# Two-layer trunk: retention with convolution, sparse attention, and routed experts

A Trainium2 kernel in Tile, and a series of changes to it. Each change is traced through the code, then its result is given.

The kernel runs two layers over 256 tokens of width 2048: `even`, `moe(0)`, `odd`, `moe(1)` and `final`, called in that order by `build`. `plan` lists the weight chunks of the main path in order of use, `pump` loads the chunks into pages of one 21-slot tag under `ringmax` and `self.free`, and `take` hands them out strictly in list order. `dense` splits each half or quarter of a weight chunk into a rounded float32r part and a remainder (`split`) and multiplies both on the TensorEngine, while ScalarE, VectorE and GPSIMD evacuate, normalise and subtract. `moe` works through sixteen experts in eight pairs, gathering tokens by one-hot matmuls, and `last_down` finishes expert 15 one block of 512 columns at a time. In layer 0 it also splits the first weight chunk of `odd` ahead of time into `self.early`; semaphores and slots are ordered by the framework from the tile accesses.

## The inputs

The reference program's inputs, by name, type and shape:

~~~text
x: float32 [1, 256, 2048]
even_w_in: float32 [1, 2048, 6144]
even_ret_gn_g: float32 [1, 1024]
even_conv_w: float32 [1, 31, 1024]
even_conv_b: float32 [1, 1024]
even_conv_ln_g: float32 [1, 1024]
even_conv_ln_b: float32 [1, 1024]
even_w_out: float32 [1, 2048, 2048]
odd_w_in: float32 [1, 2048, 4176]
odd_w_out: float32 [1, 2048, 2048]
mix_ln_g: float32 [2, 2048]
mix_ln_b: float32 [2, 2048]
moe_w_gu: float32 [2, 16, 2048, 1024]
moe_w_down: float32 [2, 16, 512, 2048]
ffn_ln_g: float32 [2, 2048]
ffn_ln_b: float32 [2, 2048]
router_w: float32 [2048, 16]
router_b: float32 [16]
~~~

## The kernel

This version passes the check below. Parts that the changes do not touch are left out, as marked.

~~~python
import math
from collections import deque
from contextlib import ExitStack
import numpy as np
import concourse.bass as bass
import concourse.tile as tile
from concourse import mybir
from concourse.bass import ds
F32 = mybir.dt.float32
F32R = mybir.dt.float32r
I32 = mybir.dt.int32
BF16 = mybir.dt.bfloat16
AF = mybir.ActivationFunctionType
ALU = mybir.AluOpType
AX = mybir.AxisListType
PSUM = bass.MemoryType.PSUM
P = 128
D = 2048
S = 256
KT = D // P
FF = 512
NE = 16
CAP = 64
ALPHA = 4.0 ** 0.25
EPS = 1e-5
NEG = -3.0e38
TAPS = 31
C_ID, C_IOTA, C_TRI, C_SEL, C_KW, C_LOW, C_CAUS, C_N = 0, 128, 192, 320, 336, 352, 368, 496
R_COS, R_SIN, R_DEC, R_N = 0, 256, 512, 2048
O_COS, O_SIN, O_ICOS, O_ISIN, O_N = 0, 128, 256, 320, 384
# ... lines 31 to 45 left out
    def tab(half):
        inv = (f(10000.0) ** (-np.arange(half, dtype=f) / f(half))).astype(f)
        ang = (pos[:, None] * inv[None]).astype(f)
        lay = lambda a: a.astype(f).reshape(2, P, half).transpose(1, 0, 2).reshape(P, 2 * half)
        return lay(np.cos(ang)), lay(np.sin(ang))
# ... lines 51 to 64 left out
    def __init__(self, col, n, ops, done, korder=(0, 1, 2, 3), flip=False):
        self.col, self.n, self.ops, self.done, self.korder, self.flip = col, n, ops, done, korder, flip
        self.acc = None
class Trunk:
    NPG = 21
    def __init__(self, tc, a, out, dbg=None, upto=99):
        self.tc, self.nc, self.a, self.out, self.dbg, self.upto = tc, tc.nc, a, out, dbg or {}, upto
        self.st = ExitStack()
        self.tasks = deque()
        self.early = deque()
    def page(self, name, shape=None, dtype=F32):
        assert self.free > 0, name
        self.free -= 1
        return self.pages.tile(shape or [P, 2048], dtype, name=name, tag="pg", bufs=self.NPG)
    def drop(self, n=1):
        self.free += n
        self.pump()
    def plan(self):
        a = self.a
        ch = []
        def dense(w, cols, korders):
            for (c0, n), ko in zip(cols, korders):
                if n == 512:
                    for kc in ko:
                        ch.append((w[kc * 512:(kc + 1) * 512, c0:c0 + n].rearrange("(c p) n -> p c n", p=P), [P, 4, n]))
                else:
                    ch.append((w[:, c0:c0 + n].rearrange("(c p) n -> p c n", p=P), [P, 16, n]))
        def moe(layer):
            for e in range(NE):
                for k in range(8):
                    ch.append((a["moe_w_gu"][layer, e, k * 256:(k + 1) * 256, :].rearrange("(c p) n -> p c n", p=P), [P, 2, 1024]))
                for k in range(4):
                    if e < NE - 1:
                        ch.append((a["moe_w_down"][layer, e, k * P:(k + 1) * P, :].rearrange("(c p) n -> p c n", p=P), [P, 1, 2048]))
                    else:
                        ch.append((a["moe_w_down"][layer, e, :, k * 512:(k + 1) * 512].rearrange("(c p) n -> p c n", p=P), [P, 4, 512]))
        std, cf = (0, 1, 2, 3), (2, 3, 0, 1)
        self.ecols = [4096, 5120, 4608, 5632, 0, 512, 1024, 1536, 2048, 2560, 3072, 3584]
# ... lines 103 to 115 left out
    def pump(self):
        while self.next < len(self.chunks) and self.ring < self.ringmax and self.free > 0:
            src, shape = self.chunks[self.next]
            t = self.page(f"w{self.next}", shape)
            self.nc.sync.dma_start(t, src)
            self.got[self.next] = t
            self.ring += 1
            self.next += 1
    def rings(self, n):
        self.ringmax = n
        self.pump()
    def take(self):
        if self.use >= self.next:
            self.pump()
        i = self.use
        self.use += 1
        return i, self.got[i]
    def done_chunk(self, i):
        del self.got[i]
        self.ring -= 1
        self.drop()
    def psum(self, name):
        return self.pps.tile([P, 512], F32, name=name, tag="ps", bufs=4)
    def bank(self, name):
        return self.pac.tile([P, 512], F32, name=name, tag="acc", bufs=4)
    def dump(self, name, ap):
        if name in self.dbg:
            self.nc.gpsimd.dma_start(self.dbg[name], ap)
    def bg(self, budget):
        paused = []
        while self.tasks and budget > 0:
            g = self.tasks.popleft()
            while True:
# ... lines 149 to 152 left out
                if c < 0:
                    paused.append(g)
                    break
                budget -= c
                if budget <= 0:
                    paused.append(g)
                    break
        self.tasks.extendleft(reversed(paused))
    def flush(self):
        while self.tasks:
            self.bg(1e9)
    def units(self, groups):
        us = []
        for g in groups:
            if g.n == 512:
                n = 0
                for kc in g.korder:
                    for s in range(2):
                        us.append(dict(g=g, k=kc * 4 + s * 2, first=n == 0, last=n == 7, sub=s, nsub=2, w=2))
                        n += 1
            else:
                for s in range(4):
                    us.append(dict(g=g, k=s * 4, first=s == 0, last=s == 3, sub=s, nsub=4, w=4))
        return us
    def split(self, u, eng=None):
        nc = self.nc
        g = u["g"]
        if self.early and eng is None:
            u["sp"] = self.early.popleft()["sp"]
            return
        if u["sub"] == 0:
            self.cur = self.take()
        i, t = self.cur
        w = u["w"]
        sp = self.page("sp", [P, 2, w, g.n], F32R)
        src = t[:, u["sub"] * w:(u["sub"] + 1) * w, :]
        nc.scalar.activation(sp[:, 0], src, AF.Copy)
        self.nsplit += 1
        eng = eng or (nc.gpsimd if self.nsplit % 3 == 0 and self.pool_split else nc.vector)
        eng.tensor_tensor(sp[:, 1], src, sp[:, 0].bitcast(F32), ALU.subtract)
        u["sp"] = sp
        if u["sub"] == u["nsub"] - 1:
            self.done_chunk(i)
    def mm(self, u):
# ... lines 197 to 200 left out
        if u["first"]:
            g.acc = [self.bank("acc") for _ in range(1 if g.flip else 2)]
        w = u["w"]
        at = lambda x, k: x[k // 8][:, k % 8, :]
        order = [(kk, t) for t in range(2) for kk in range(w)] if u["last"] else [(kk, t) for kk in range(w) for t in range(2)]
        if g.flip:
            order = [(kk, 0) for kk in range(w)]
        for kk, t in order:
# ... lines 209 to 211 left out
            if g.flip:
# ... lines 213 to 215 left out
                nc.tensor.matmul(ac, wl, xh, start=False, stop=en)
            else:
                ac = g.acc[t]
                x = slice(t * P, (t + 1) * P)
# ... lines 220 to 223 left out
    def dense(self, groups, hooks=None, budget=1.3, ahead=2):
# ... lines 225 to 227 left out
        for i, u in enumerate(us):
            for f in hooks.get(("pre", i), ()):
                f()
            while n < min(len(us), i + ahead + 1):
                self.split(us[n])
                n += 1
            self.mm(u)
# ... lines 235 to 239 left out
    def setup(self):
# ... lines 241 to 243 left out
        self.base = st.enter_context(tc.tile_pool(name="base", bufs=1))
        self.pages = st.enter_context(tc.tile_pool(name="pages", bufs=1))
        self.free = self.NPG
        self.pac = st.enter_context(tc.tile_pool(name="pac", bufs=1, space=PSUM))
        self.pps = st.enter_context(tc.tile_pool(name="pps", bufs=1, space=PSUM))
        st.enter_context(tc.manual_schedule())
        b = self.base
        self.cst = b.tile([P, C_N], F32, name="cst")
# ... lines 252 to 268 left out
        self.vecs = b.tile([P, P], F32, name="vecs")
        self.tri = b.tile([P, P], BF16, name="tri")
        self.ones = b.tile([P, P], BF16, name="ones")
        nc.gpsimd.memset(self.ones, 1.0)
        nc.gpsimd.tensor_copy(self.tri, self.cst[:, C_TRI:C_TRI + P])
        self.neghalf = b.tile([P, 4], F32, name="neghalf")
        nc.gpsimd.memset(self.neghalf, -0.5)
        self.rw = b.tile([P, KT, 32], F32, name="rw")
        nc.gpsimd.memset(self.rw, 0.0)
        self.rb = b.tile([P, 16], F32, name="rb")
        self.stats = b.tile([P, 2, 4, 6], F32, name="stats")
        self.mv = b.tile([P, 2, 2], F32, name="mv")
        self.rs = b.tile([P, 4], F32, name="rs")
        self.tiny = b.tile([P, 1], F32, name="tiny")
    def table(self, func):
        self.nc.scalar.activation(self.tiny, self.neghalf[:, 0:1], func)
    def load_small(self):
        nc, a = self.nc, self.a
        q = nc.scalar
        cw = self.actp.tile([TAPS, 1024], F32, name="cwrow", tag="t4", bufs=3)
        q.dma_start(cw, a["even_conv_w"][0])
        cv = self.actp.tile([24, P], F32, name="crow")
        for i, n in enumerate(("even_conv_b", "even_conv_ln_g", "even_conv_ln_b")):
            q.dma_start(cv[i * 8:(i + 1) * 8, :], a[n].rearrange("l (c p) -> (l c) p", p=P))
        v = self.actp.tile([P, P], F32, name="vrow")
        for i, n in enumerate(("mix_ln_g", "mix_ln_b", "ffn_ln_g", "ffn_ln_b")):
            nc.gpsimd.dma_start(v[i * 32:(i + 1) * 32, :], a[n].rearrange("l (c p) -> (l c) p", p=P))
        self.gng = self.actp.tile([P, 1024], F32, name="gng")
        q.dma_start(self.gng[0:1, :], a["even_ret_gn_g"])
        self.cvec = self.actp.tile([P, 24], F32, name="cvec")
        self.cw = self.actp.tile([P, 8, 32], F32, name="cw")
        def task():
# ... lines 301 to 310 left out
            nc.vector.tensor_copy(self.cw[:, :, :TAPS], ps2[:, 0:8, :TAPS])
            nc.gpsimd.partition_broadcast(self.gng, self.gng[0:1, :])
            self.pool_split = True
            yield 0.6
            self.ret = self.page("ret", [P, R_N])
            nc.gpsimd.dma_start(self.ret, a["c_ret"])
            nc.gpsimd.dma_start(self.rw[:, :, 0:16], a["router_w"].rearrange("(c p) e -> p c e", p=P))
            nc.gpsimd.dma_start(self.rb, a["router_b"].rearrange("(o e) -> o e", o=1).to_broadcast([P, 16]))
        self.tasks.append(task())
    def halves(self, name):
        return [self.page(f"{name}{i}", [P, 8, S], F32R) for i in range(2)]
    def even(self):
        nc = self.nc
        est = ExitStack()
        self.actp = ap = est.enter_context(self.tc.tile_pool(name="acte", bufs=1))
        self.load_small()
        xhi, xlo = self.halves("xhi"), self.halves("xlo")
        def xprep(kp):
            def f():
                ps = self.psum("psx").rearrange("p (k n) -> p k n", k=2)
                for j in range(2):
                    for t in range(2):
                        c = (2 * kp + j) * P
                        nc.tensor.transpose(ps[:, j, t * P:(t + 1) * P], self.acc[t][:, c:c + P], self.ident)
                s = slice(2 * kp % 8, 2 * kp % 8 + 2)
                hi, lo = xhi[kp // 4][:, s, :], xlo[kp // 4][:, s, :]
                nc.scalar.activation(hi, ps, AF.Copy)
                nc.vector.tensor_tensor(lo, ps, hi.bitcast(F32), ALU.subtract)
            return f
        trig = lambda o, t: self.ret[:, o + t * 128:o + (t + 1) * 128]
        pg = {}
        t4 = lambda n: ap.tile([P, 2, 512], F32, name=n, tag="t4", bufs=3)
        held = {}
        def ga_done(j):
            def f(ac):
                held[j] = t4("ga")
                for t in range(2):
                    nc.scalar.activation(held[j][:, t, :], ac[t], AF.Copy)
            return f
        def gb_done(j):
            def f(ac):
                sg = t4("sg")
                for t in range(2):
                    nc.scalar.activation(sg[:, t, :], ac[t], AF.Sigmoid)
                    nc.vector.tensor_tensor(sg[:, t, :], sg[:, t, :], held[j][:, t, :], ALU.mult)
                self.tasks.append(conv(j, sg))
            return f
        def conv(j, u):
# ... lines 359 to 380 left out
        def conv_ln():
# ... lines 382 to 384 left out
            st = ap.tile([P, 2, 2, 6], F32, name="cst6")
            mv = ap.tile([P, 2, 2], F32, name="cmv")
            rs = ap.tile([P, 2], F32, name="crs")
# ... lines 388 to 421 left out
                def task():
                    yield -1
                    for b2 in range(2):
                        ps = self.psum("psq").rearrange("p (k n) -> p k n", k=2)
                        for b in range(2):
                            for t in range(2):
                                c = (b2 * 2 + b) * P
                                nc.tensor.transpose(ps[:, b, t * P:(t + 1) * P], r[:, t, c:c + P], self.ident)
                        nc.scalar.activation(dst[:, j * 4 + b2 * 2:j * 4 + b2 * 2 + 2, :], ps, AF.Copy)
                        yield 0.0
                self.tasks.appendleft(task())
            return f
        def v_done(j):
            def f(ac):
                if j == 0:
                    pg["v"], pg["yn"] = self.page("v", [P, 2, 1024]), self.page("yn", [P, 2, 1024])
                for t in range(2):
                    nc.scalar.activation(pg["v"][:, t, j * 512:(j + 1) * 512], ac[t], AF.Copy)
                for h in (2 * j, 2 * j + 1):
                    self.tasks.appendleft(retention(h)) if j == 0 and h == 0 else self.tasks.insert(1, retention(h))
            return f
        def retention(h):
# ... lines 444 to 450 left out
            at = ap.tile([P, 384], F32, name="at", tag="at", bufs=2)
# ... lines 452 to 459 left out
            st = ap.tile([P, 2, 6], F32, name="gst", tag="gst", bufs=2)
            mv = ap.tile([P, 2, 2], F32, name="gmv", tag="gmv", bufs=2)
            rs = ap.tile([P, 2], F32, name="grs", tag="grs", bufs=2)
# ... lines 463 to 469 left out
            for t in range(2):
                nc.vector.tensor_scalar(yn[:, t, vs], yn[:, t, vs], mv[:, t, 0:1], rs[:, t:t + 1], op0=ALU.subtract, op1=ALU.mult)
                nc.gpsimd.tensor_tensor(yn[:, t, vs], yn[:, t, vs], self.gng[:, vs], ALU.mult)
            if h == 3:
                self.drop(4)
            yield 0.7
        def g_done(j):
            def f(ac):
                sg = t4("sgt")
                for t in range(2):
                    nc.scalar.activation(sg[:, t, :], ac[t], AF.Silu)
                held["g", j] = sg
            return f
        cc = {}
        def cc_ops():
            return cc["hi"], cc["lo"]
        def start_out():
            self.flush()
            self.drop(4)
            cc["hi"], cc["lo"] = self.halves("cchi"), self.halves("cclo")
            for c in range(0, 8, 2):
                hi, lo = cc["hi"][1][:, c:c + 2, :], cc["lo"][1][:, c:c + 2, :]
                nc.scalar.activation(hi, pg["cy"][:, c:c + 2, :], AF.Copy)
                nc.vector.tensor_tensor(lo, pg["cy"][:, c:c + 2, :], hi.bitcast(F32), ALU.subtract)
            for j in range(2):
                nc.vector.tensor_tensor(held["g", j], held["g", j], pg["yn"][:, :, j * 512:(j + 1) * 512], ALU.mult)
            self.drop(2)
        def ret_T(j, b2):
            def f():
                sg = held["g", j]
                ps = self.psum("psr").rearrange("p (k n) -> p k n", k=2)
                for b in range(2):
                    for t in range(2):
                        c = (b2 * 2 + b) * P
                        nc.tensor.transpose(ps[:, b, t * P:(t + 1) * P], sg[:, t, c:c + P], self.ident)
                k = j * 4 + b2 * 2
                hi, lo = cc["hi"][0][:, k:k + 2, :], cc["lo"][0][:, k:k + 2, :]
                nc.scalar.activation(hi, ps, AF.Copy)
                nc.vector.tensor_tensor(lo, ps, hi.bitcast(F32), ALU.subtract)
# ... lines 509 to 515 left out
        def close_act():
            est.close()
            self.rings(12)
            self.table(AF.Sigmoid)
# ... lines 520 to 525 left out
    def rstd(self, out, var):
        nc = self.nc
        nc.gpsimd.tensor_scalar(out, var, EPS, None, op0=ALU.add)
        nc.gpsimd.tensor_tensor(out, out, self.neghalf[:, 0:out.shape[1]], ALU.pow)
    def rope(self, out, ps, cos, sin, heads, half):
        nc = self.nc
# ... lines 532 to 535 left out
        t = self.actp.tile([P, 2, heads, half], F32, name="rp", tag="rp", bufs=2)
# ... lines 537 to 539 left out
        nc.vector.tensor_tensor(t[:, 1], x[:, :, 0, :], s, ALU.mult)
        nc.gpsimd.tensor_tensor(o[:, :, 0, :], o[:, :, 0, :], t[:, 0], ALU.subtract)
        nc.gpsimd.tensor_tensor(o[:, :, 1, :], o[:, :, 1, :], t[:, 1], ALU.add)
    def z_done(self, c):
        nc = self.nc
        def f(ac):
            for t in range(2):
                z = self.acc[t][:, c * 512:(c + 1) * 512]
                nc.vector.scalar_tensor_tensor(z, z, ALPHA, ac[t], op0=ALU.mult, op1=ALU.add)
                nc.vector.bn_stats(self.stats[:, t, c, :], z)
                if c == 3:
                    self.moments(t)
        return f
    def moments(self, t):
        V = self.nc.vector
        mv, rs = self.mv, self.rs
        V.bn_aggr(mv[:, t, :], self.stats[:, t].rearrange("p a b -> p (a b)"))
        V.tensor_scalar(mv[:, t, 1:2], mv[:, t, 1:2], EPS, None, op0=ALU.add)
        self.nc.gpsimd.tensor_tensor(rs[:, t:t + 1], mv[:, t, 1:2], self.neghalf[:, 0:1], ALU.pow)
    def norm(self, c):
        nc = self.nc
        mv, rs = self.mv, self.rs
        if c == 0:
            nc.vector.scalar_tensor_tensor(rs[:, 3:4], mv[:, 1, 0:1], -1.0, rs[:, 1:2], op0=ALU.mult, op1=ALU.mult)
        z = [self.acc[t][:, c * 512:(c + 1) * 512] for t in range(2)]
        nc.vector.tensor_scalar(z[0], z[0], mv[:, 0, 0:1], rs[:, 0:1], op0=ALU.subtract, op1=ALU.mult)
        nc.scalar.activation(z[1], z[1], AF.Identity, bias=rs[:, 3:4], scale=rs[:, 1:2])
    def norms(self, kp):
        for c in ((0, 1), (2,), (3,))[kp] if kp < 3 else ():
            self.norm(c)
    def turned(self, kp, out, gc, bc):
# ... lines 571 to 576 left out
        for j in range(2):
            k = 2 * kp + j
            g, b = self.vecs[:, gc + k:gc + k + 1], self.vecs[:, bc + k:bc + k + 1]
            if j:
                nc.scalar.activation(out[:, j, :], ps[:, j, :], AF.Identity, bias=b, scale=g)
            else:
                nc.vector.tensor_scalar(out[:, j, :], ps[:, j, :], g, b, op0=ALU.mult, op1=ALU.add)
    def route(self, mp, hT):
        nc = self.nc
        sm = lambda n, w=16, dt=F32: mp.tile([P, 2, w], dt, name=n)
        V = nc.vector
# ... lines 588 to 592 left out
        part = mp.tile([P, S], F32, name="part")
# ... lines 594 to 603 left out
        p6 = mp.tile([P, 8, 6], F32, name="p6")
# ... lines 605 to 608 left out
        gt, eq = mp.tile([P, 8, 4, 4], F32, name="rgt"), mp.tile([P, 8, 4, 4], F32, name="req")
# ... lines 610 to 631 left out
        self.gate, self.slot, self.gov = sm("gate"), sm("slot"), sm("gov")
        ws, wa = sm("ws", 1), sm("wa")
        V.tensor_tensor(wa, aff, o1, ALU.mult)
        pos = pp[:, 0:32].rearrange("p (t e) -> p t e", t=2)
        V.scalar_tensor_tensor(self.slot, pos, 1.0, o1, op0=ALU.add, op1=ALU.mult)
        self.onehot(0)
        V.tensor_reduce(ws, wa, AX.X, ALU.add)
        V.reciprocal(ws, ws)
        V.tensor_tensor(self.gate, wa, ws.to_broadcast([P, 2, 16]), ALU.mult)
        yield
        V.scalar_tensor_tensor(self.gov, pos, float(self.cap), self.gate, op0=ALU.is_ge, op1=ALU.mult)
        mxf = mp.tile([P, 1], F32, name="mxf")
        V.tensor_reduce(mxf, pp[:, 32:48], AX.X, ALU.max)
        self.mx = mp.tile([1, 1], I32, name="mx")
        V.tensor_copy(self.mx, mxf[0:1, :])
    def onehot(self, i):
        nc = self.nc
        pt = self.PT[i] = self.mp.tile([P, 2, 192], F32, name="pt", tag="pt", bufs=2)
        for j in range(2):
            for t in range(2):
                e = 2 * i + j
                nc.vector.tensor_scalar(pt[:, t, j * 64:(j + 1) * 64], self.iota, self.slot[:, t, e:e + 1], None, op0=ALU.is_equal)
        nc.gpsimd.tensor_copy(pt[:, :, 128:192], pt[:, :, 0:64])
    def moe(self, layer, before_last=None):
        nc = self.nc
        V = nc.vector
        mst = ExitStack()
        mp = self.mp = mst.enter_context(self.tc.tile_pool(name="moe", bufs=1))
        gc, bc = layer * 16, 32 + layer * 16
        self.PT, X, Y, GT = {}, {}, {}, {}
        wide = lambda n, w: mp.tile([P, 2048 // w, w], F32, name=n, tag="wide", bufs=2)
# ... lines 663 to 668 left out
        def back(c, t):
            ps = (self.bank if t else self.psum)("psh")
            for b in range(4):
                k = c * 4 + b
                nc.tensor.transpose(ps[:, b * P:(b + 1) * P], hT[k // 8][:, k % 8, t * P:(t + 1) * P], self.ident)
            o = h[t][:, c * 512:(c + 1) * 512]
            if t:
                nc.scalar.activation(o, ps, AF.Copy)
            else:
                V.tensor_copy(o, ps)
        todo = [(c, t) for c in range(4) for t in range(2)]
# ... lines 680 to 689 left out
        def gather(i, c):
            ps = self.psum("psg")
            for b in range(4):
                k = c * 4 + b
                for t in range(2):
                    nc.tensor.matmul(ps[:, b * P:(b + 1) * P], h[t][:, k * P:(k + 1) * P], self.PT[i][:, t, 0:P], start=t == 0, stop=t == 1)
            if c == 0:
                X[i] = wide("X", P)
            (nc.vector.tensor_copy if c % 2 == 0 else lambda o, x: nc.scalar.activation(o, x, AF.Copy))(
                X[i][:, c * 4:(c + 1) * 4, :], ps.rearrange("p (k n) -> p k n", k=4))
        def gates(i):
            ps = self.psum("psp").rearrange("p (o n) -> p o n", o=2)
            pg = self.psum("pgs")
            pt = self.PT[i]
            for o in range(2):
                for t in range(2):
                    nc.tensor.transpose(ps[:, o, t * P:(t + 1) * P], pt[:, t, o * 64:o * 64 + P], self.ident)
            for o in range(2):
                for t in range(2):
                    nc.tensor.matmul(pg[:, o * 2:o * 2 + 2], pt[:, t, o * 64:o * 64 + P], self.gate[:, t, 2 * i:2 * i + 2], start=t == 0, stop=t == 1)
            g = mp.tile([P, 2, S], F32R, name="gtt", tag="gtt", bufs=2)
            nc.scalar.activation(g, ps, AF.Copy)
            gs = mp.tile([P, 4], F32, name="gs", tag="gsl", bufs=2)
            V.tensor_copy(gs, pg[:, 0:4])
            GT[i] = g, gs
        def gu(i, j):
            ps = self.bank("pgu")
            for c in range(8):
                if i == 0 and j == 0 and c % 2 == 0:
                    gather(0, c // 2)
                n, w = self.take()
                wv = w.rearrange("p k (ab h f) -> p k ab h f", ab=2, h=2)
                for kk in range(2):
                    k = c * 2 + kk
                    for h in range(2):
                        nc.tensor.matmul(ps[h * 64:(h + 1) * 64, :], X[i][:, k, j * 64:(j + 1) * 64], wv[:, kk, :, h, :], start=k == 0, stop=k == KT - 1)
                self.done_chunk(n)
            sl = mp.tile([P, 256], F32, name="sl", tag="sl", bufs=2)
            nc.scalar.activation(sl, ps[:, 0:256], AF.Silu)
            V.tensor_tensor(sl, sl, ps[:, 256:512], ALU.mult)
            return sl
        def turn(sl):
            ps = self.psum("pst")
            for c in range(2):
                nc.tensor.transpose(ps[:, c * P:(c + 1) * P], sl[:, c * P:(c + 1) * P], self.ident)
            gT = mp.tile([P, 2, P], F32, name="gT", tag="gT", bufs=2)
            nc.scalar.activation(gT, ps[:, 0:256].rearrange("p (c n) -> p c n", c=2), AF.Copy)
            return gT
        def weigh(i, j, half, po, c0):
            r = slice(half * 64, (half + 1) * 64)
            o = half ^ j
            g = GT[i][1][r, o * 2 + j:o * 2 + j + 1]
            n = po.shape[1]
            hi, lo = (y[r, o, c0:c0 + n] for y in Y[i])
            nc.scalar.activation(hi, po[r, :], AF.Copy, scale=g)
            V.scalar_tensor_tensor(lo, po[r, :], g, hi.bitcast(F32), op0=ALU.mult, op1=ALU.subtract)
        def down(i, j, gT):
            po = [self.bank("pdn") for _ in range(2)]
            for kk in range(4):
                n, w = self.take()
                h, c = divmod(kk, 2)
                wv = w[:, 0, :].rearrange("p (m o n) -> p o m n", o=2, n=256)
                for b in range(2):
                    for half in range(2):
                        nc.tensor.matmul(po[b][half * 64:(half + 1) * 64, :], gT[:, c, h * 64:(h + 1) * 64], wv[:, half ^ j, 2 * b:2 * b + 2, :], start=kk == 0, stop=kk == 3)
                self.done_chunk(n)
            if j == 0:
                Y[i] = [self.page(f"Y{n}{i}", [P, 2, 1024], F32R) for n in "hl"]
            for b in range(2):
                for half in range(2):
                    weigh(i, j, half, po[b], b * 512)
        def placed(i, t, c, ps, begun=False):
            for o in range(2):
                for n in range(2):
                    nc.tensor.matmul(ps[:, o * 256:(o + 1) * 256], GT[i][0][:, o, t * P:(t + 1) * P], Y[i][n][:, o, c * 256:(c + 1) * 256],
                                     start=n == 0 and not begun, stop=n == 1, skip_group_check=begun)
        def spread(i, t, c):
            ps = self.psum("psa")
            placed(i, t, c, ps)
            z = self.acc[t][:, c * 512:(c + 1) * 512]
            if i == 0:
                V.scalar_tensor_tensor(z, h[t][:, c * 512:(c + 1) * 512], ALPHA, ps, op0=ALU.mult, op1=ALU.add)
            else:
                V.tensor_tensor(z, ps, z, ALU.add)
            return z
        def scatter(i):
            if i == 0:
                self.acc = [self.page(f"z{t}") for t in range(2)]
            for t in range(2):
                for c in range(4):
                    spread(i, t, c)
            self.drop(2)
        def last_down(gT, early):
            begun = {}
            def begin(b, alloc):
                for t in range(2):
                    ps = begun[b, t] = alloc("psb")
                    nc.tensor.matmul(ps, self.ident, self.acc[t][:, b * 512:(b + 1) * 512], start=True, stop=False, skip_group_check=True)
            def finish(b):
                for t in range(2):
                    if (b, t) in begun:
                        ps = begun[b, t]
                        placed(7, t, b, ps, True)
                        nc.scalar.activation(self.acc[t][:, b * 512:(b + 1) * 512], ps, AF.Copy)
                        V.bn_stats(self.stats[:, t, b, :], ps)
                    else:
                        V.bn_stats(self.stats[:, t, b, :], spread(7, t, b))
                    if b == 3:
                        self.moments(t)
            begin(2, self.bank)
            for b in range(4):
                n, w = self.take()
                po = self.bank("pdn")[:, 0:256]
                for kk in range(4):
                    h, c = divmod(kk, 2)
                    for half in range(2):
                        o = (half ^ 1) * 256
                        nc.tensor.matmul(po[half * 64:(half + 1) * 64, :], gT[:, c, h * 64:(h + 1) * 64], w[:, kk, o:o + 256], start=kk == 0, stop=kk == 3)
                self.done_chunk(n)
                for half in range(2):
                    weigh(7, 1, half, po, b * 256)
                if b:
                    finish(b - 1)
                if b == 1:
                    begin(3, self.psum)
            for u in early:
                self.split(u, nc.gpsimd)
                self.early.append(u)
            finish(3)
            self.drop(2)
        rv = None
        self.ringmax = 17
        for i in range(8):
            if i == 7:
                self.ringmax = 8
            if i < 7:
                self.onehot(i + 1)
            sl = gu(i, 0)
            if i:
                scatter(i - 1)
            else:
                gates(0)
                self.ringmax = 15
            down(i, 0, turn(sl))
            if i < 7:
                gather(i + 1, 0)
                gather(i + 1, 1)
            sl = gu(i, 1)
            if i < 7:
                gather(i + 1, 2)
                gather(i + 1, 3)
                gates(i + 1)
                down(i, 1, turn(sl))
            if i == 1:
                rv = nc.values_load(self.mx[0:1, 0:1], min_val=0, max_val=S)
        gT = turn(sl)
        self.overflow(layer, rv, h, wide)
        if before_last:
            before_last()
        last_down(gT, self.units([Group(0, 512, None, None)])[:2] if layer == 0 else ())
        mst.close()
    def overflow(self, layer, rv, h, wide):
        nc, a, tc = self.nc, self.a, self.tc
        V = nc.vector
        wg, wd = a["moe_w_gu"][layer], a["moe_w_down"][layer]
        at = lambda k: hT[k // 8][:, k % 8, :]
        hT = [wide("ohT", S) for i in range(2)]
        gT = self.page("ogT", [P, 8, S])
        ow = [self.page(f"ow{i}") for i in range(2)]
        gv = self.mp.tile([P, 2, 1], F32, name="ogv")
        with tc.If(rv > self.cap):
            for k in range(KT):
                ps = self.psum("oph")
                for t in range(2):
                    nc.tensor.transpose(ps[:, t * P:(t + 1) * P], h[t][:, k * P:(k + 1) * P], self.ident)
                V.tensor_copy(at(k), ps[:, 0:S])
            with tc.For_i(0, NE, 1) as e:
                for f in range(4):
                    ps = self.psum("opg")
                    for ab in range(2):
                        w = ow[ab].rearrange("p (c n) -> p c n", c=KT)
                        c0 = ab * FF + f * P
                        nc.sync.dma_start(w, wg[ds(e, 1), :, c0:c0 + P].rearrange("o (c p) n -> p (o c) n", p=P))
                        for k in range(KT):
                            nc.tensor.matmul(ps[:, ab * S:(ab + 1) * S], w[:, k, :], at(k), start=k == 0, stop=k == KT - 1)
                    nc.scalar.activation(gT[:, 4 + f, :], ps[:, 0:S], AF.Silu)
                    V.tensor_tensor(gT[:, f, :], gT[:, 4 + f, :], ps[:, S:2 * S], ALU.mult)
                V.tensor_copy(gv, self.gov[:, :, ds(e, 1)])
                for c in range(4):
                    w = ow[c % 2].rearrange("p (c n) -> p c n", c=4)
                    nc.sync.dma_start(w, wd[ds(e, 1), :, c * 512:(c + 1) * 512].rearrange("o (c p) n -> p (o c) n", p=P))
                    for t in range(2):
                        ps = self.psum("opd")
                        for f in range(4):
                            nc.tensor.matmul(ps, gT[:, f, t * P:(t + 1) * P], w[:, f, :], start=f == 0, stop=f == 3)
                        z = self.acc[t][:, c * 512:(c + 1) * 512]
                        V.scalar_tensor_tensor(z, ps, gv[:, t, :], z, op0=ALU.mult, op1=ALU.add)
        self.drop(5)
    def odd(self):
        nc = self.nc
        V = nc.vector
        ost = ExitStack()
        self.actp = ap = ost.enter_context(self.tc.tile_pool(name="acto", bufs=1))
        self.ringmax = 5
        tab = ap.tile([P, O_N], F32, name="tab")
        nc.sync.dma_start(tab, self.a["c_dsa"])
        tv = lambda o, w: tab[:, o:o + 2 * w].rearrange("p (t d) -> p t d", t=2)
        cos, sin, icos, isin = tv(O_COS, 64), tv(O_SIN, 64), tv(O_ICOS, 32), tv(O_ISIN, 32)
        caus = self.caus
        h32 = [self.page(f"h32{i}", [P, 8, S]) for i in range(2)]
        hhi, hlo = self.halves("hhi"), self.halves("hlo")
        def fold(kp):
            def f():
                self.norms(kp)
                self.turned(kp, h32[kp // 4][:, 2 * kp % 8:2 * kp % 8 + 2, :], 64, 96)
            return f
        def parts(kp):
            def f():
                s = slice(2 * kp % 8, 2 * kp % 8 + 2)
                h, hi, lo = h32[kp // 4][:, s, :], hhi[kp // 4][:, s, :], hlo[kp // 4][:, s, :]
                nc.scalar.activation(hi, h, AF.Copy)
                V.tensor_tensor(lo, h, hi.bitcast(F32), ALU.subtract)
            return f
        def back():
            for _ in range(8):
                yield -1
            for c in range(4):
                for t in range(2):
                    ps = self.psum("psh")
                    for b in range(4):
                        k = c * 4 + b
                        nc.tensor.transpose(ps[:, b * P:(b + 1) * P], h32[k // 8][:, k % 8, t * P:(t + 1) * P], self.ident)
                    nc.scalar.activation(self.acc[t][:, c * 512:(c + 1) * 512], ps, AF.Copy)
                yield -1
            self.drop(2)
        self.tasks.append(back())
        t4 = lambda n: ap.tile([P, 2, 512], F32, name=n, tag="t4", bufs=3)
        held = {}
        def lazy(name, shape=None):
            if name not in held:
                held[name] = self.page(name, shape)
            return held[name]
# ... lines 932 to 934 left out
        misc = ap.tile([P, 1152], F32, name="misc")
        sc, wk, mb = misc[:, 0:384], misc[:, 384:768], misc[:, 768:1152]
        kiT = ap.tile([P, S], F32, name="kiT")
        kw80 = misc[0:80, 0:256]
        k2 = misc[:, 256:512].rearrange("p (t r d) -> p t r d", t=2, r=2)
        wi = ap.tile([P, 2, 16], F32, name="wi")
        def kiwi_done(ac):
            kw = kw80
            nc.scalar.activation(kw, ac[0][:80, 0:S], AF.Copy)
            def task():
# ... lines 945 to 950 left out
                V.tensor_scalar(wi, ps[:, 0:2, 64:80], 1.0 / 32.0, None, op0=ALU.mult)
                nc.gpsimd.tensor_copy(k2[:, :, 1, :], k2[:, :, 0, :])
                yield 1.0
                yield -1
# ... lines 955 to 958 left out
                yield from index()
            self.tasks.append(task())
        def turn(r, dst, c0):
            yield -1
            for b2 in range(2):
                ps = self.psum("psq").rearrange("p (k n) -> p k n", k=2)
                for b in range(2):
                    for t in range(2):
                        c = (b2 * 2 + b) * P
                        nc.tensor.transpose(ps[:, b, t * P:(t + 1) * P], r[:, t, c:c + P], self.ident)
                nc.scalar.activation(dst[:, c0 + b2 * 2:c0 + b2 * 2 + 2, :], ps, AF.Copy)
        def qi_done(j):
            def f(ac):
                r = t4("qir")
                for t in range(2):
                    self.rope(r[:, t, :], ac[t], icos[:, t, :], isin[:, t, :], 8, 32)
                self.tasks.append(turn(r, qiT(), j * 4))
            return f
        def index():
            yield -1
            for blk in range(8):
                for h2 in range(2):
# ... lines 981 to 985 left out
                    rel = ap.tile([P, 384], F32, name="rel", tag="rel", bufs=2)
                    nc.scalar.activation(rel, ps[:, 0:384], AF.Relu)
                    for s, t in ((slice(0, P), 0), (slice(P, 384), 1)):
                        if h == 0:
                            V.tensor_scalar(sc[:, s], rel[:, s], wi[:, t, h:h + 1], None, op0=ALU.mult)
                        else:
                            V.scalar_tensor_tensor(sc[:, s], rel[:, s], wi[:, t, h:h + 1], sc[:, s], op0=ALU.mult, op1=ALU.add)
                yield 1.2
            for o in (0, 256):
                V.tensor_tensor(sc[:, o:o + P], sc[:, o:o + P], caus, ALU.add)
            m8 = ap.tile([P, 2, 8], F32, name="m8")
            for i in range(8):
                cur = wk if i else sc
                for s, t in ((slice(0, P), 0), (slice(P, 384), 1)):
                    V.max(m8[:, t, :], cur[:, s])
# ... lines 1001 to 1008 left out
        def k_done(ac):
            r = t4("kr")
            for t in range(2):
                self.rope(r[:, t, :], ac[t], cos[:, t, :], sin[:, t, :], 4, 64)
            self.tasks.appendleft(turn(r, kT(), 0))
        def v_done(ac):
            for t in range(2):
                nc.scalar.activation(v()[:, t, :], ac[t], AF.Copy)
        def q_done(j):
            def f(ac):
# ... lines 1019 to 1026 left out
                def task():
# ... lines 1028 to 1033 left out
                    while ts or live:
                        if ts:
                            live.append(ts.pop(0))
                        for g in list(live):
                            for c in g:
                                yield c
                                break
                            else:
                                live.remove(g)
                        yield -1
                self.tasks.append(task())
            return f
        def attend(h, b, qT):
# ... lines 1047 to 1050 left out
            p = ap.tile([P, 384], F32, name="p", tag="p", bufs=3)
            mx = ap.tile([P, 2], F32, name="amx", tag="amx", bufs=3)
            sm = ap.tile([P, 2], F32, name="asm", tag="asm", bufs=3)
# ... lines 1054 to 1067 left out
            pT = ap.tile([P, 384], F32, name="pT", tag="pT", bufs=2)
# ... lines 1069 to 1079 left out
        def halves(ks):
            for k in ks:
                i, s = k // 8, slice(k % 8, k % 8 + 2)
                nc.scalar.activation(oo["hi"][i][:, s, :], held["oT"][i][:, s, :], AF.Copy)
                V.tensor_tensor(oo["lo"][i][:, s, :], held["oT"][i][:, s, :], oo["hi"][i][:, s, :].bitcast(F32), ALU.subtract)
        def start_out():
            while held["heads"] < 12:
                self.bg(1e9)
            self.drop(4)
            oo["hi"], oo["lo"] = self.halves("ohi"), self.halves("olo")
            halves(range(0, 12, 2))
        def last_heads():
            self.flush()
            halves((12, 14))
            self.drop(4)
        def close_act():
            ost.close()
            self.rings(12)
            self.table(AF.Sigmoid)
# ... lines 1099 to 1105 left out
        for i in range(1, 7):
            hooks["pre", i] = ([fold(i + 2)] if i + 2 < 8 else []) + [parts(i + 1)]
        self.dense(gin + gout, hooks)
        self.drop(4)
    def final_rows(self):
        nc = self.nc
        self.rows = []
        for n in ("ffn_ln_g", "ffn_ln_b"):
            r = self.page("row" + n)
            nc.gpsimd.dma_start(r[0:1, :], self.a[n][1:2, :])
            nc.gpsimd.partition_broadcast(r, r[0:1, :])
            self.rows.append(r)
    def final(self):
        nc = self.nc
        V = nc.vector
# ... lines 1121 to 1123 left out
        for c in range(4):
            s = slice(c * 512, (c + 1) * 512)
            self.norm(c)
            for t in range(2):
                z = self.acc[t][:, s]
                eng = V if t == 0 else nc.gpsimd
                eng.tensor_tensor(z, z, g[:, s], ALU.mult)
                V.tensor_tensor(z, z, b[:, s], ALU.add)
                nc.sync.dma_start(orow[:, t, s], z)
    def build(self):
        self.setup()
        for n, f in enumerate((self.even, lambda: self.moe(0), self.odd, lambda: self.moe(1, before_last=self.final_rows), self.final)):
            f()
            if self.upto == n + 1 and n < 3:
                for t in range(2):
                    if "acc" in self.dbg:
                        self.nc.gpsimd.dma_start(self.dbg["acc"][:, t, :], self.acc[t])
                break
        self.st.close()
_INS = ['x', 'even_w_in', 'even_ret_gn_g', 'even_conv_w', 'even_conv_b', 'even_conv_ln_g', 'even_conv_ln_b', 'even_w_out',
        'odd_w_in', 'odd_w_out', 'mix_ln_g', 'mix_ln_b', 'moe_w_gu', 'moe_w_down', 'ffn_ln_g', 'ffn_ln_b', 'router_w', 'router_b']
def kernel(**inputs):
# ... lines 1146 to 1149 left out
    for name, a in [(n, inputs[n]) for n in _INS] + list(constants().items()):
        a = np.ascontiguousarray(a)
        arrays[f"in_{name}_dram"] = a
        aps[name] = nc.dram_tensor(f"in_{name}_dram", a.shape, mybir.dt.from_np(a.dtype), kind="ExternalInput").ap()
    out = nc.dram_tensor("out_0_dram", (1, S, D), F32, kind="ExternalOutput").ap()
# ... lines 1155 to 1159 left out
~~~

## The check

Each version is built for the chip and then run in the instruction-level simulator with its race detector on. The run must end, and the outputs must be finite and agree with the reference within bounds. A version can fail by a data race (a PSUM bank conflict among them), a semaphore race, a deadlock, NaN or inf, wrong values, a read of memory that it has not written, or a refusal by the build. The simulator fills memory that was never written with NaN and refuses most reads of bytes that still belong to an earlier tile. Tile gives a tile its slot at its first write; tiles of one tag take their slots in the order in which the code first writes them, while other ready work may be reordered; a deadlock over slots is found when the kernel is built.

## Change 1, to the kernel above

~~~diff
--- before.py
+++ after.py
@@ -808,6 +808,9 @@
                 self.done_chunk(n)
                 for half in range(2):
                     weigh(7, 1, half, po, b * 256)
+                for u in early if b == 1 else ():
+                    self.split(u, nc.gpsimd)
+                    self.early.append(u)
                 if b:
                     finish(b - 1)
                 if b == 1:
~~~

The change runs the loop over `early` inside `last_down` at `b == 1`, ahead of `finish(0)` and `begin(3, self.psum)`, in addition to the run after the loop. Two things are to be checked: whether `self.early` gives each unit of the next `dense` the `sp` of its own weights, and whether the takes at `b == 2` and `b == 3` still return down-projection chunks.

`early` is one list of two dicts from `self.units`. Each run of the loop calls `self.split(u, nc.gpsimd)`, which stores `u["sp"] = sp` in the dict, and appends that dict. After both runs the deque is u0, u1, u0, u1, and each dict keeps only its later `sp`. In `odd`, `u["sp"] = self.early.popleft()["sp"]` therefore gives units 0 and 1 the same weights as units 2 and 3, taken from the sixth chunk. Units 0 and 1 need the fifth.

Passes 0 and 1 take down chunks 0 and 1. The split at `b == 1` takes down chunk 2, because `take` only counts `self.use` upward. Pass 2 then takes down chunk 3 and pass 3 the fifth chunk, which belongs to `odd`. All are `[P, 4, 512]`, so `w[:, kk, o:o + 256]` is valid each time.

Blocks 2 and 3 of expert 15 thus use weights of other columns or another matrix. That happens before `dense` pops anything, so `self.acc` is already wrong when `odd` adds its own error.

Verdict: it gives wrong values.

Result: the version gave wrong values.

~~~text
output 0 (1, 256, 2048): relative error 7.641e-02 (under 2e-2 is asked for); farthest at (0, 134, 657): 2.655888557434082 for 1.7359894514083862
~~~

## Change 2, to the kernel above

~~~diff
--- before.py
+++ after.py
@@ -812,9 +812,6 @@
                     finish(b - 1)
                 if b == 1:
                     begin(3, self.psum)
-            for u in early:
-                self.split(u, nc.gpsimd)
-                self.early.append(u)
             finish(3)
             self.drop(2)
         rv = None
~~~

The change deletes the loop in `last_down` that splits the units of `early` and appends them to `self.early`. Two things are to be checked: whether `dense` in `odd`, with `self.early` empty, takes its chunks in the order of its units, and whether the `sp` pages now first written there find slots beside `h32`, `hhi` and `hlo`.

`take` returns `i, self.got[i]` for `i = self.use` and adds one to `self.use`. The four passes of `last_down` use the four down chunks, leaving `self.use` at the fifth. With the deque empty, `if self.early and eng is None` is false, so unit 0 of `odd`, with `sub` 0, takes the fifth chunk. Unit 1 reuses `self.cur` and releases it, and unit 2 takes the sixth. That is the pairing of units and chunks which the deleted loop produced, so the order holds.

From `i == 7`, `ringmax` is 8, and twenty chunks are finished before `last_down`, so the ring is at most 8. With two `self.acc` pages and six for `h32`, `hhi` and `hlo`, 16 of 21 are counted. `ahead=2` splits units 0, 1 and 2 before the first `mm`: three `sp` pages, 19 in all. Unit 1 also hands back a chunk, and `self.ringmax = 5` keeps it from being replaced. Three `sp` pages were live at that `mm` with the loop too, so every page finds a slot.

Verdict: it passes the check.

Result: the version passed the check.

## Change 3, on top of change 2

~~~diff
--- before.py
+++ after.py
@@ -797,8 +797,9 @@
                     if b == 3:
                         self.moments(t)
             begin(2, self.bank)
+            ws = [self.take() for b in range(4)]
             for b in range(4):
-                n, w = self.take()
+                n, w = ws[b]
                 po = self.bank("pdn")[:, 0:256]
                 for kk in range(4):
                     h, c = divmod(kk, 2)
@@ -808,6 +809,9 @@
                 self.done_chunk(n)
                 for half in range(2):
                     weigh(7, 1, half, po, b * 256)
+                for u in early if b == 2 else ():
+                    self.split(u, nc.gpsimd)
+                    self.early.append(u)
                 if b:
                     finish(b - 1)
                 if b == 1:
~~~

The change takes all four down chunks into `ws` before the loop of `last_down`, and splits the units of `early` at `b == 2`. Two things are to be checked: whether the `self.take()` inside `split` returns the first chunk of `odd`, and whether `ringmax` and `self.free` let `self.got` hold every chunk when taken and leave slots for both `sp` pages.

`ws = [self.take() for b in range(4)]` advances `self.use` past the four down chunks before any pass begins, and pass `b` reads `ws[b]`. At `b == 2` the unit with `sub` 0 executes the fifth take, the chunk that follows the down weights. Nothing between the two splits writes `self.cur`, so `sub` 1 reads the other half of that chunk and releases it. Each dict is split once and appended once. Units 0 and 1 of `odd` pop those two entries, and unit 2 takes the sixth chunk. The pairing is right.

At `i == 7` `ringmax` becomes 8. `pump` runs on every `drop`, the last time before `ws` in `self.drop(5)` of `overflow`. The pages counted in `last_down` in layer 0 are two of `self.acc`, two of `Y[7]` and up to eight of the ring: 12 of 21. Eight chunks thus fit, four down and those following, and each finished pass lets another load. The two `sp` pages raise the count to 14. In layer 1 `early` is `()`, so nothing splits there; `final_rows` holds two more pages, but only the four down chunks are left, 10 pages in all. Every take finds its chunk.

Verdict: it passes the check.

Result: the version passed the check.

## Change 4, on top of change 3

~~~diff
--- before.py
+++ after.py
@@ -816,6 +816,9 @@
                     finish(b - 1)
                 if b == 1:
                     begin(3, self.psum)
+            for u in early:
+                self.split(u, nc.gpsimd)
+                self.early.append(u)
             finish(3)
             self.drop(2)
         rv = None
~~~

The change adds a loop over `early` after the loop of `last_down`, so the same units are split and appended at `b == 2` and again before `finish(3)`. Two things are to be checked: whether the four entries of `self.early` hold the `sp` of the first four units of `odd` in order, and whether every `sp` page allocated is later read and dropped.

`ws` already holds the four down chunks, so the split at `b == 2` makes the fifth take and the loop after the passes makes the sixth. These are the right chunks for units 0, 1 and units 2, 3. The entries are not copies, however: `early` contains two dicts, and `self.early.append(u)` queues a reference. The second `self.split(u, nc.gpsimd)` runs `u["sp"] = sp` on the same dict, so u0, u1, u0, u1 all carry the sixth chunk. `split` in `odd` pops with `self.early.popleft()["sp"]`, and units 0 and 1 receive weights of other contraction rows. The first group of `odd` loses the fifth chunk and multiplies the sixth by two different slices of the input.

Four calls count out four `sp` pages, and four units pop without allocating, which is still one page per unit. The pair written at `b == 2` is referenced by no dict afterwards; only the subtraction in `split` reads it, and no matmul does. No slot is held up. The projection finishes with finite, wrong sums.

Verdict: it gives wrong values.

Result: the version gave wrong values.

~~~text
output 0 (1, 256, 2048): relative error 5.783e-02 (under 2e-2 is asked for); farthest at (0, 134, 657): 2.6426053047180176 for 1.7359894514083862
~~~
